# A change to a kernel

A Trainium2 kernel in Tile for eight cores. Each change is traced through the code before it is run; then its result is given, and at the end why.

## The inputs

From the reference program:

~~~python
D_MODEL = 1024
BATCH = 1
SEQ = 512
DEPTH = 2
DEC_BATCH = 1
DEC_SEQ = 256
PAST_LEN = 128
D_MIX = D_MODEL
N_GROUPS = 4
W_GROUP = D_MIX // N_GROUPS
H_A = 4
NOPE_A = 64
ROPE_A = 32
V_A = W_GROUP // H_A
Q_LORA = 192
KV_LORA = 128
H_B = 4
DK_B = 32
DV_B = W_GROUP // H_B
W_C = W_GROUP
H_C = 4
BW_C = W_C // H_C
CONV_W = 4
CONV_PAD_L = CONV_W // 2
LRU_C = 8.0
H_D = 4
KV_H_D = 2
HD_D = W_GROUP // H_D
GRID_W = 64
ROPE_THETA = 500000.0
ROPE_FRAC = 4
MLA_ROPE_THETA = 10000.0
AXIAL_THETA = 10000.0
Q_BLOCK = 128
EPS = 1e-6
IN_SIZES = (Q_LORA, KV_LORA, ROPE_A, W_GROUP,
            H_B * 2 * DK_B, H_B * 2 * DK_B, H_B * DV_B, W_GROUP,
            W_C, W_GROUP,
            H_D * HD_D, KV_H_D * HD_D, KV_H_D * HD_D, W_GROUP)
N_IN = sum(IN_SIZES)
kernel_name = 'hybrid_hymba_encoder_two_groups'
~~~

The reference program's inputs, by name, type and shape, before any split over the cores:

~~~text
x_prompt: bfloat16 [1, 512, 1024]
x_sample: bfloat16 [1, 256, 1024]
c_prompt: bfloat16 [1, 1024]
c_sample: bfloat16 [1, 1024]
ada_w: bfloat16 [2, 1024, 3072]
ada_b: bfloat16 [2, 3072]
norm_g: bfloat16 [2, 1024]
w_in: bfloat16 [2, 1024, 2912]
mla_q_norm: bfloat16 [2, 192]
mla_w_uq: bfloat16 [2, 192, 384]
mla_kv_norm: bfloat16 [2, 128]
mla_w_ukv: bfloat16 [2, 128, 512]
diff_lambda: bfloat16 [2, 4, 32]
diff_subln: bfloat16 [2, 64]
lru_conv_w: bfloat16 [2, 4, 256]
lru_conv_b: bfloat16 [2, 256]
lru_wa: bfloat16 [2, 2, 4, 64, 64]
lru_ba: bfloat16 [2, 2, 256]
lru_wx: bfloat16 [2, 2, 4, 64, 64]
lru_bx: bfloat16 [2, 2, 256]
lru_lambda: bfloat16 [2, 2, 256]
gqa_q_norm: bfloat16 [2, 64]
gqa_k_norm: bfloat16 [2, 64]
w_out: bfloat16 [2, 1024, 1024]
final_norm: bfloat16 [1024]
~~~

## The kernel

This version passes the check below. Parts that the changes do not touch are left out, as marked.

~~~python
import math
import numpy as np
import ml_dtypes
import concourse.bass as bass
from concourse import mybir
AF = mybir.ActivationFunctionType
ALU = mybir.AluOpType
AX = mybir.AxisListType
BF = mybir.dt.bfloat16
F16 = mybir.dt.float16
F32 = mybir.dt.float32
F32R = mybir.dt.float32r
# ... lines 13 to 71 left out
    def add(self, name, eng, dur, deps, fn, alloc=(), uses=(), lat=0.0, rel=0.0, bias=0.0):
        assert name not in self.t, name
        self.t[name] = dict(eng=eng, dur=dur, deps=list(deps), fn=fn, alloc=list(alloc), uses=list(uses), lat=lat, rel=rel, bias=bias)
        self.order.append(name)
        return name
# ... lines 77 to 147 left out
def kernel(tc, ins, outs):
    nc = tc.nc
    V, S, G, T, Y = nc.vector, nc.scalar, nc.gpsimd, nc.tensor, nc.sync
# ... lines 151 to 158 left out
    with tc.sbuf_pool(name="one", bufs=1) as P1, tc.sbuf_pool(name="wk", bufs=1) as PW, tc.psum_pool(name="ps", bufs=1) as PP, tc.manual_schedule(engines={mybir.EngineType.SP, mybir.EngineType.Pool}):
        NB = {"z": 4, "u": 2, "x": 2}
        def ps(shape, dt=F32, name="pst"):
            if name[0] == "z" or name in ("smaj", "convps", "gateps", "xo"):
                tag = "z"
            elif name in ("latps", "qps", "kvps", "qkps", "vps", "ptps", "xps", "ogp", "vecT", "vec2T", "yp", "xcp"):
                tag = "u"
            else:
                tag = "x"
            return PP.tile(shape, dt, name=name, tag=tag, bufs=NB[tag])
        def rsqrt_steps(v, shape, tag):
            y = PW.tile(shape, F32, name="rq_y", tag="rqy" + tag)
            t = PW.tile(shape, F32, name="rq_t", tag="rqt" + tag)
            st = [lambda: V.tensor_scalar(y[:].bitcast(I32), v[:].bitcast(I32), -0.5, 1597463007.0, op0=ALU.mult, op1=ALU.add)]
            for _ in range(2):
                st.append(lambda: V.scalar_tensor_tensor(t[:], y[:], -0.5, y[:], op0=ALU.mult, op1=ALU.mult))
                st.append(lambda: V.tensor_mul(t[:], t[:], v[:]))
                st.append(lambda: V.scalar_tensor_tensor(y[:], t[:], 1.5, y[:], op0=ALU.add, op1=ALU.mult))
# ... lines 177 to 182 left out
        pid = Y.partition_id()
        vec = P1.tile([46, 128], BF, name="vec")
        vec2 = P1.tile([20, 128], BF, name="vec2")
        V.memset(vec2[:], 0.0)
        xin = P1.tile([96, 1024], BF, name="xin")
        con = P1.tile([128, 512], BF, name="con")
        Y.dma_start(out=vec[0:8], in_=ins["c_prompt"].rearrange("o (k p) -> (o k) p", p=128))
        S.dma_start(out=vec[8:16], in_=ins["c_sample"].rearrange("o (k p) -> (o k) p", p=128))
        Y.dma_start(out=con[:], in_=con_d[:])
# ... lines 192 to 202 stand in the diff
            "g4": (512, [(1120, 1376), (1632, 1888)]),
            "g3": (512, [(2144, 2656)]),
            "g5": (512, [(352, 608), (1376, 1632)]),
            "g6": (512, [(1888, 2144), (2656, 2912)]),
        }
        def load_g(l, names, Q):
            w = ins["w_in"][l].rearrange("(k p) d -> p k d", p=128)
            out = {}
            for name in names:
                width, parts = GR[name]
                t = P1.tile([128, 8, width], BF, name=f"w_{name}_{l}", tag="w_" + name)
                o = 0
                for a, b in parts:
                    Q.dma_start(out=t[:, :, o:o + b - a], in_=w[:, :, a:b])
# ... lines 217 to 228 stand in the diff
        bro = P1.tile([96, 640], BF, name="bro")
        sel = P1.tile([64, 128], F32, name="sel")
        gwb = P1.tile([64, 2, 4, 32], BF, name="gwb")
        scr = P1.tile([1, 16], F16, name="scr")
        scf = P1.tile([1, 16], F32, name="scf")
        idb = con[:, 0:128]
# ... lines 235 to 240 left out
        vecT_ps = ps([128, 46], BF, "vecT")
        T.transpose(vecT_ps[:], vec[:], idb[0:46, 0:46])
# ... lines 243 to 245 left out
        S.activation(cth[:], vecT[:, 0:16], AF.Tanh, scale=0.5)
        csl = P1.tile([128, 16], F32, name="csl")
        V.scalar_tensor_tensor(csl[:], cth[:], 1.0, vecT[:, 0:16], op0=ALU.add, op1=ALU.mult)
# ... lines 249 to 264 left out
        MA = {}
# ... lines 266 to 271 left out
        def mod_add(l, mp):
            mine = P1.tile([128, 3, 2], F32, name=f"modm{l}")
# ... lines 274 to 277 left out
        def mod_ag(l, mine):
            allm = P1.tile([128, 8, 6], F32, name=f"mod{l}")
            MA[l] = allm
            with tc.collective(replica_groups=RG, shared_outs=[allm[:]], sems=1) as cc:
                (r,) = cc.sems
                inc = cc.remote_dma_broadcast_einops(allm[:], mine[:].rearrange("p a b -> p (a b)"), remote_sem=r, repeat="R p f -> S p R f")
                cc.wait_inc(r, inc, acquire=[allm[:]])
        def mod_fin(l):
            allm = MA[l]
            m = allm[:].rearrange("p r (i c) -> p (r i) c", c=2)
            gs = P1.tile([128, 8, 2], F32, name=f"gs{l}")
            V.scalar_tensor_tensor(gs[:], m[:, 8:16, :], 1.0, bc(vecT[:, 16 + 8 * l:24 + 8 * l], 2, 2), op0=ALU.add, op1=ALU.mult)
            gate = P1.tile([128, 8, 2], F32, name=f"gate{l}")
            V.tensor_scalar_mul(gate[:], m[:, 16:24, :], 0.5)
            mods[l] = (gs, m[:, 0:8, :], gate, allm)
        sBq = P1.tile([96, 8, 192], F16, name="sBq")
        sBv = P1.tile([96, 8, 128], F16, name="sBv")
        sAq = P1.tile([96, 8, 192], F32, name="sAq")
        sAv = P1.tile([96, 8, 64], F16, name="sAv")
        V.memset(sAq[:, 4:8, :], 0.0)
        PR = [{}, {}]
        def params_lat():
            vp2 = ps([128, 20], BF, "vec2T")
            T.transpose(vp2[:], vec2[:], idb[0:20, 0:20])
            v2 = P1.tile([128, 20], F32, name="vec2Ts")
# ... lines 303 to 312 left out
        def params_d(l):
# ... lines 314 to 326 left out
        def params_lam(l):
            p = PR[l]
            lam_init = 0.8 - 0.6 * math.exp(-0.3 * l)
            p["subln"] = P1.tile([96, 64], F32, name=f"subln{l}")
            V.tensor_scalar_mul(p["subln"][:], bro[:, 256 + 64 * l:320 + 64 * l], 1.0 - lam_init)
            lv = bro[:, 384 + 128 * l:512 + 128 * l].rearrange("p (a b) -> p a b", a=4)
            lp = PW.tile([96, 2, 32], F32, name="lam_p", tag="lamp")
            V.tensor_mul(lp[:], lv[:, 0::2, :], lv[:, 1::2, :])
            p["ls"] = PW.tile([96, 2], F32, name="lam_s", tag=f"lams{l}")
            V.tensor_reduce(p["ls"][:], lp[:], axis=AX.X, op=ALU.add)
        def params_lam2(l):
            p = PR[l]
            p["le"] = PW.tile([96, 2], F32, name="lam_e", tag=f"lame{l}")
            S.activation(p["le"][:], p["ls"][:], AF.Exp)
# ... lines 341 to 345 left out
        def params_conv(l, v2):
# ... lines 347 to 356 left out
        def stats_rs():
            sp_ = ps([128, 96], F32, "ssx")
            for h in range(2):
                sq = PW.tile([128, 4, 96], F32R, name="sqx", tag=f"sqx{h}")
                S.activation(sq[:], xT[:, 4 * h:4 * h + 4], AF.Square)
                for k in range(4):
                    T.matmul(sp_[:], ones[:], sq[:, k, :], start=(h + k == 0), stop=(h == 1 and k == 3))
            v = PW.tile([128, 96], F32, name="vx", tag="vx")
            V.tensor_scalar(v[:], sp_[:], 1.0 / 1024, EPS, op0=ALU.mult, op1=ALU.add)
            return rsqrt(v, [128, 96], "x")
        def a2a(items):
            with tc.collective(replica_groups=RG, shared_outs=[d[:] for d, s, pt in items], sems=len(items)) as cc:
                incs = []
                for i, (d, s, pt) in enumerate(items):
                    incs.append(cc.remote_dma_broadcast_einops(d[:], s[:], remote_sem=cc.sems[i], rearrange=pt))
                for i, (d, s, pt) in enumerate(items):
                    cc.wait_inc(cc.sems[i], incs[i], acquire=[d[:]])
        TR = [(0, 64), (64, 96)]
# ... lines 375 to 381 stand in the diff
        Y.dma_start(out=vec2[6:8, 0:64], in_=ins["lru_ba"].rearrange("l d c -> l (d c)"))
        Y.dma_start(out=vec2[6:8, 64:128], in_=ins["lru_bx"].rearrange("l d c -> l (d c)"))
# ... lines 384 to 408 stand in the diff
            P = Plan({"z": 4, "u": 2, "x": 2, "Psb": 3, "PT": 3})
            B = {}
            add = P.add
            def rel(nm):
                return REL[nm] if l == 0 else 0.0
            def chain(base, v, shape, tag, deps, dur, out):
# ... lines 415 to 419 left out
                    st[0]()
                names.append(add(f"{base}0", "DVE", dur, deps, first, lat=0.05))
# ... lines 422 to 427 stand in the diff
                    S.activation(B[f"sq{h}"][:], xT[:, 4 * h:4 * h + 4], AF.Square)
                add(f"sq{h}", "ACT", 0.41, [], f)
            def f(h):
                if h == 0:
                    B["ssx"] = ps([128, 96], F32, "ssx")
                for k in range(4):
                    T.matmul(B["ssx"][:], ones[:], B[f"sq{h}"][:, k, :], start=(h + k == 0), stop=(h == 1 and k == 3))
            add("ssx0", "PE", 0.3, ["sq0"], lambda: f_ssx(0), alloc=[("x", "ssx")])
            f_ssx = f
            add("ssx1", "PE", 0.3, ["sq1", "ssx0"], lambda: f_ssx(1), uses=["ssx"])
            def f():
                B["vx"] = PW.tile([128, 96], F32, name="vx", tag="vx")
                V.tensor_scalar(B["vx"][:], B["ssx"][:], 1.0 / 1024, EPS, op0=ALU.mult, op1=ALU.add)
            add("vx", "DVE", 0.17, ["ssx1"], f, uses=["ssx"], lat=0.05)
# ... lines 442 to 486 left out
                    def f(i=i, ks=ks):
                        if first and i == 0:
                            B[key] = zt(name)
                        zmm(B[key], name, a, b, ks, lo=lo, start=start, stop=stop)
# ... lines 491 to 496 left out
            z1d = zgroup("z1", "g1", 0, 352, True, False, False, True, e)
            e = zgroup("z2", "g2", 0, 512, False, True, True, False, None)
            z2d = zgroup("z2", "g2", 0, 512, True, False, False, True, e)
# ... lines 500 to 503 left out
            def f():
                junk = PW.tile([96, 320], BF, name="junk", tag="junk")
                B["ssl"] = PW.tile([96, 2], F32, name="ssl", tag="ssl")
                S.activation(junk[:, 0:192], B["z1"][:, 0:192], AF.Square, scale=192 ** -0.5, accum_out=B["ssl"][:, 0:1])
                S.activation(junk[:, 192:320], B["z1"][:, 192:320], AF.Square, scale=128 ** -0.5, accum_out=B["ssl"][:, 1:2])
            add("lsq", "ACT", 0.55, [z1d], f, uses=["z1"])
            def f():
                B["vl"] = PW.tile([96, 2], F32, name="vl", tag="vl")
                V.tensor_scalar_add(B["vl"][:], B["ssl"][:], EPS)
            add("vl", "DVE", 0.07, ["lsq"], f, lat=0.05)
            rld = chain("rsl", lambda: B["vl"], [96, 2], "l", ["vl"], 0.07, "rl")
            def f():
                B["lat"] = PW.tile([96, 320], F32, name="lat", tag="lat", bufs=1)
                S.activation(B["lat"][:, 0:192], B["z1"][:, 0:192], AF.Copy, scale=B["rl"][:, 0:1])
            add("latq", "ACT", 0.3, [rld], f, uses=["z1"])
            add("latk", "DVE", 0.26, [rld, "latq"], lambda: V.tensor_scalar_mul(B["lat"][:, 192:320], B["z1"][:, 192:320], B["rl"][:, 1:2]), uses=["z1"])
            def h2(ap):
                return ap.rearrange("p (h i) -> p h i", h=2)
            def f():
                B["tk"] = PW.tile([96, 32], F32, name="tk", tag="tk")
                B["uk"] = PW.tile([96, 32], F32, name="uk", tag="uk")
# ... lines 525 to 531 stand in the diff
                B["lt"] = lt
                T.transpose(lt[0:96, 0, :], lat[:, 0:96], ident[0:96, 0:96])
                T.transpose(lt[0:96, 1, :], lat[:, 96:192], ident[0:96, 0:96])
                T.transpose(lt[:, 2, :], lat[:, 192:320], ident[0:96, 0:96])
                B["lth"] = PW.tile([128, 3, 96], F16, name="lth", tag="lth")
                B["ltl"] = PW.tile([128, 3, 96], F16, name="ltl", tag="ltl")
            add("latT", "PE", 0.35, ["latk"], f, alloc=[("u", "lt")])
# ... lines 539 to 545 stand in the diff
                    S.activation(B["lth"][0:n, c, :], B["lt"][0:n, c, :], AF.Copy, scale=p["qg"][c] if c < 2 else p["kvg"])
                def f2(c=c, n=n):
                    V.scalar_tensor_tensor(B["ltl"][0:n, c, :], B["lt"][0:n, c, :], p["qg"][c] if c < 2 else p["kvg"], B["lth"][0:n, c, :], op0=ALU.mult, op1=ALU.subtract)
                add(f"lth{c}", "ACT", 0.22, ["latT"] + (["plat"] if l == 0 else []), f1, uses=["lt"])
                add(f"ltl{c}", "DVE", 0.23, [f"lth{c}"], f2, uses=["lt"])
            def f():
                B["qp"] = ps([96, 512], F32, "qps")
                for i, lx in enumerate((B["lth"], B["ltl"])):
                    for c in range(2):
                        T.matmul(B["qp"][:, 0:384], lx[0:96, c, :], wuq[:, 2 * l + c, :], start=(i + c == 0), stop=(i + c == 2))
            add("uq", "PE", 0.8, ["ltl0", "ltl1"], f, alloc=[("u", "qp")])
            def f():
                B["kvp"] = ps([96, 512], F32, "kvps")
                for i, lx in enumerate((B["lth"], B["ltl"])):
                    T.matmul(B["kvp"][:], lx[:, 2, :], wukv[:, l, :], start=(i == 0), stop=(i == 1))
            add("ukv", "PE", 0.53, ["ltl2"], f, alloc=[("u", "kvp")])
            def zv():
                return B["z2"][:].rearrange("p (m d) -> p m d", d=32)
            def f():
                B["tB"] = PW.tile([96, 2, 8, 8], F32, name="tB", tag="tB")
                B["uB"] = PW.tile([96, 2, 8, 8], F32, name="uB", tag="uB")
                B["qkB"] = PW.tile([96, 16, 32], F32, name="qkB", tag="qkB")
# ... lines 568 to 574 stand in the diff
                S.copy(B["qkB"][:, 8:16, 8:32], zv()[:, 8:16, 8:32])
            add("passB", "ACT", 0.42, ["ropB"], f, uses=["z2"])
            slots = sBq[:].rearrange("p s (a d) -> p a s d", a=6)
# ... lines 578 to 580 left out
            add("loB", "DVE", 0.6, ["hiB"], lambda: V.tensor_sub(slots[:, 1::4], qk2(), slots[:, 0::3]))
            add("hi2B", "POOL", 0.55, ["hiB"], lambda: G.tensor_copy(slots[:, 2:5:2], slots[:, 0::3]))
            sv = sBv[:].rearrange("p (h m) f -> p h m f", m=2)
            add("vB", "ACT", 0.48, [z4d], lambda: S.copy(sv[:, :, :, 0:64], bc(B["z4"][:, 0:256].rearrange("p (h d) -> p h d", h=4), 2, 2)), uses=["z4"])
# ... lines 585 to 591 stand in the diff
                return B["kvp"][:].rearrange("p (h d) -> p h d", h=4)
            def f():
                B["tA"] = PW.tile([96, 4, 32], F32, name="tA", tag="tA")
                B["uA"] = PW.tile([96, 4, 32], F32, name="uA", tag="uA")
                V.tensor_mul(B["tA"][:].rearrange("p n (h i) -> p n h i", h=2), q4()[:, :, 64:96].rearrange("p n (h i) -> p n h i", h=2)[:, :, ::-1, :], bc(h2(tok[:, 32:64]), 1, 4))
                V.tensor_mul(B["uA"][:], q4()[:, :, 64:96], bc(tok[:, 0:32], 1, 4))
            add("ropA", "DVE", 0.4, ["uq"], f, uses=["qp"])
            add("addA", "DVE", 0.2, ["ropA"], lambda: V.tensor_add(sAq[:, 0:4, 64:96], B["uA"][:], B["tA"][:]))
            add("qnA", "ACT", 0.26, ["ropA"], lambda: S.copy(sAq[:, 0:4, 0:64], q4()[:, :, 0:64]), uses=["qp"])
            def f():
                S.copy(sAq[:, 0:4, 96:160], k4()[:, :, 0:64])
                S.copy(sAv[:, 0:4, :], k4()[:, :, 64:128])
            add("kvA", "ACT", 0.53, ["ukv"], f, uses=["kvp"])
            def zd():
# ... lines 606 to 612 stand in the diff
            def f():
                B["sqd"] = PW.tile([96, 6, 64], F32, name="sqd", tag="sqd")
                S.activation(B["sqd"][:], zd(), AF.Square, scale=0.125)
            add("sqd", "ACT", 0.37, [e], f, uses=["z3"])
            def f():
                B["vd"] = PW.tile([96, 6], F32, name="vd", tag="vd")
                V.tensor_reduce(B["vd"][:], B["sqd"][:], axis=AX.X, op=ALU.add)
            add("vd", "DVE", 0.47, ["sqd"], f)
            add("vde", "DVE", 0.07, ["vd"], lambda: V.tensor_scalar_add(B["vd"][:], B["vd"][:], EPS), lat=0.05)
            rdd = chain("rsd", lambda: B["vd"], [96, 6], "d", ["vde"], 0.07, "rd")
            def f():
                B["uD"] = PW.tile([96, 6, 64], F32, name="uD", tag="uD")
                V.tensor_mul(B["uD"][:], zd(), p["DC"][:])
# ... lines 626 to 628 left out
            def f():
                B["tD"] = PW.tile([96, 6, 64], F32, name="tD", tag="tD")
                for ax in range(2):
                    V.tensor_mul(hv(B["tD"], ax), hv(zd(), ax)[:, :, ::-1, :], hv(p["DS"], ax))
            add("tD", "DVE", 0.54, ["sqd"] + e2, f, uses=["z3"])
            add("addD", "DVE", 0.47, ["uD", "tD"], lambda: V.tensor_add(B["uD"][:], B["uD"][:], B["tD"][:]))
            add("qD", "DVE", 0.34, ["addD", rdd], lambda: V.tensor_mul(sAq[:, 4:8, 0:64], B["uD"][:, 0:4], bc(B["rd"][:, 0:4], 2, 64)))
            add("kD", "DVE", 0.34, ["addD", rdd], lambda: V.tensor_mul(sAq[:, 4:8, 96:160].rearrange("p (g r) d -> p g r d", r=2), bc(B["uD"][:, 4:6], 2, 2), bc(bc(B["rd"][:, 4:6], 2, 2), 3, 64)))
            add("vD", "ACT", 0.26, [z3d], lambda: S.copy(sAv[:, 4:8, :].rearrange("p (g r) d -> p g r d", r=2), bc(B["z3"][:, 384:512].rearrange("p (g d) -> p g d", g=2), 2, 2)), uses=["z3"])
# ... lines 638 to 646 stand in the diff
                    B["sp"] = sp
                add("softplus", "ACT", 2.6, ["plat"], f)
                def f():
                    B["ns"] = P1.tile([64, 2], F32, name="ns")
                    B["sp4"] = P1.tile([64, 2], F32, name="sp4")
                    V.tensor_scalar_mul(B["ns"][:], B["sp"][:], -4.0)
                    V.tensor_scalar_mul(B["sp4"][:], B["sp"][:], 4.0)
                    for i in range(2):
                        PR[i]["ns"] = B["ns"][:, i:i + 1]
# ... lines 656 to 666 stand in the diff
            gt = P1.tile([96, 1024], F32, name=f"gt{l}", tag="gt")
            gtv = gt[:].rearrange("p (h d) -> p h d", d=64)
            for nm, o0 in (("g5", 0), ("g6", 512)):
                last = zgroup("z" + nm, nm, 0, 512, False, True, True, True, None)
                def f1(nm=nm):
                    B["t" + nm] = PW.tile([96, 512], F16, name="gth", tag="gth" + nm)
                    S.activation(B["t" + nm][:], B["z" + nm][:], AF.Tanh, scale=0.5)
                def f2(nm=nm, o0=o0):
                    V.scalar_tensor_tensor(gt[:, o0:o0 + 512], B["t" + nm][:], 1.0, B["z" + nm][:], op0=ALU.add, op1=ALU.mult)
# ... lines 676 to 678 left out
            add("gsub", "POOL", 0.68, ["gmg5"] + plam, lambda: G.tensor_mul(gbv, gbv, bc(p["subln"][:], 1, 4)))
            def prep_v(m, rv, eng, dep):
                def f1():
                    B["vt" + m] = PW.tile([128, 6, 64], F16, name=f"vt{m}", tag=f"vt{m}", bufs=1)
                    vp = ps([128, 6, 64], F32, "vps")
# ... lines 684 to 735 left out
            def attention(m, pairs, qkdeps):
# ... lines 737 to 739 left out
                for j in range(6):
                    a, b, nch, c0 = geo(j)
                    nq = 8 * (b - a)
                    def fS(j=j, a=a, b=b, nq=nq):
# ... lines 744 to 746 left out
                        for i, (q_, k_) in enumerate(pr_):
                            T.matmul(sp_[:, 0:nq], q_[:, j * 128:(j + 1) * 128], k_[:].rearrange("p (r t) -> p r t", r=8)[:, :, a:b], start=(i == 0), stop=(i == len(pr_) - 1))
                    def fM(j=j, nq=nq):
                        V.tensor_reduce(B["nm" + m][:, j:j + 1], B[f"S{m}{j}"][:, 0:nq], axis=AX.X, op=ALU.max, negate=True)
                    def fE(j=j, nq=nq):
                        B[f"P{m}{j}"] = PW.tile([128, 512], F16, name="P" + m, tag="Psb", bufs=3)
                        S.activation(B[f"P{m}{j}"][:, 0:nq], B[f"S{m}{j}"][:, 0:nq], AF.Exp, bias=B["nm" + m][:, j:j + 1], accum_out=B["sm" + m][:, j:j + 1])
                    def fT(j=j, nch=nch):
                        B[f"T{m}{j}"] = ps([128, 4, 128], F16, "ptps")
                        for c in range(nch):
                            T.transpose(B[f"T{m}{j}"][:, c, :], B[f"P{m}{j}"][:, c * 128:(c + 1) * 128], idh[:])
                    def fP(j=j, nch=nch):
                        B[f"PT{m}{j}"] = PW.tile([128, 4, 128], F16, name="PT" + m, tag="PTsb", bufs=3)
                        V.tensor_copy(B[f"PT{m}{j}"][:, 0:nch], B[f"T{m}{j}"][:, 0:nch])
                    def fV(j=j, nch=nch, c0=c0):
                        if j == 0:
                            B["op" + m] = ps([128, 6, 64], F32, "opv" + m)
                        for c in range(nch):
                            T.matmul(B["op" + m][:, j, :], B[f"PT{m}{j}"][:, c, :], B["vt" + m][:, c0 + c, :], start=(c == 0), stop=(c == nch - 1))
                    half = 1.0 if j < 4 else 0.55
# ... lines 767 to 773 stand in the diff
                def f():
                    B["rec" + m] = PW.tile([128, 6], F32, name=f"rec{m}", tag=f"rec{m}")
                    V.reciprocal(B["rec" + m][:], B["sm" + m][:])
# ... lines 777 to 783 stand in the diff
            def f():
                B["xcT"] = PW.tile([64, 776], F32R, name="xcT", tag="xcT", bufs=1)
                for a, b in ((0, 2), (514, 518), (774, 776)):
                    G.memset(B["xcT"][:, a:b].bitcast(F32), 0.0)
            add("xc0", "POOL", 0.1, [], f)
            def f():
                B["xcp"] = ps([64, 8, 96], F16, "xcp")
                for r in range(8):
                    T.transpose(B["xcp"][:, r, :], rBv[:, r, 64:128], idh[0:96, 0:96])
            add("xcp", "PE", 0.5, ["a2aB"], f, alloc=[("u", "xcp")])
            add("xce0", "ACT", 0.48, ["xcp", "xc0"], lambda: S.copy(B["xcT"][:, 2:514].rearrange("p (r t) -> p r t", r=8), B["xcp"][:, :, 0:64]), uses=["xcp"])
            add("xce1", "ACT", 0.26, ["xcp", "xc0"], lambda: S.copy(B["xcT"][:, 518:774].rearrange("p (r t) -> p r t", r=8), B["xcp"][:, :, 64:96]), uses=["xcp"])
            X2 = PW.tile([128, 768], F32R, name="X2", tag="X2", bufs=1)
            TT = PW.tile([128, 768], F32, name="TT", tag="TT", bufs=1)
            Hc = PW.tile([128, 768], F32, name="cA", tag="cA", bufs=1)
            thc = PW.tile([128, 768], F32, name="cT", tag="cT", bufs=1)
            va = PW.tile([128, 768], F32, name="cV", tag="cV", bufs=1)
            ix = PW.tile([128, 768], F32, name="cI", tag="cI", bufs=1)
            hs = PW.tile([128, 768], F16, name="hs", tag="hs", bufs=1)
            oc = PW.tile([96, 8, 32], F16, name="oc", tag="oc", bufs=1)
            rC = PW.tile([96, 8, 32], F16, name="rC", tag="rC", bufs=1)
            for i, (o, n, off) in enumerate(((0, 512, 0), (512, 256, 516))):
                def f1(i=i, o=o, n=n, off=off):
                    B[f"cp{i}"] = ps([128, 512], F32, "convps")
                    for j in range(4):
                        T.matmul(B[f"cp{i}"][:, 0:n], p["conv"][:, j, :], B["xcT"][:, off + j:off + j + n], start=(j == 0), stop=(j == 3))
                def f2(i=i, o=o, n=n):
                    S.activation(X2[:, o:o + n], B[f"cp{i}"][:, 0:n], AF.Identity, bias=p["convb"][:])
                def f3(i=i, o=o, n=n):
                    B[f"gp{i}"] = ps([128, 512], F32, "gateps")
                    T.matmul(B[f"gp{i}"][:, 0:n], p["gw"][:].rearrange("p w o -> p (w o)"), X2[0:64, o:o + n], start=True, stop=True)
                def f4(i=i, o=o, n=n):
                    S.activation(TT[:, o:o + n], B[f"gp{i}"][:, 0:n], AF.Tanh, bias=p["gb"], scale=0.5)
                h_ = n / 512.0
                add(f"cv{i}", "PE", 1.1 * h_, [f"xce{i}"] + pconv, f1, alloc=[("z", f"cp{i}")])
                add(f"cx{i}", "ACT", 0.57 * h_ + 0.05, [f"cv{i}"], f2, uses=[f"cp{i}"])
                add(f"cg{i}", "PE", 0.3 * h_, [f"cx{i}"], f3, alloc=[("z", f"gp{i}")])
                add(f"ct{i}", "ACT", 0.57 * h_ + 0.05, [f"cg{i}"], f4, uses=[f"gp{i}"])
# ... lines 822 to 828 stand in the diff
                for q0, cc_ in ((64, (0, 512)), (96, (511, 767))):
# ... lines 830 to 836 stand in the diff
            def f():
                B["hp"] = ps([64, 2, 8, 32], F32, "hp")
                for r in range(8):
                    T.matmul(B["hp"][:, 0, r, :], hs[hi, r * 64:r * 64 + 64], hsum[hi], start=True, stop=True)
                for r in range(8):
                    T.matmul(B["hp"][0:32, 1, r, :], hs[hi, 512 + r * 32:512 + r * 32 + 32], hsum[hi], start=True, stop=True)
            add("hp", "PE", 0.6, ["sc0", "sc1"], f, alloc=[("x", "hp")])
            def f():
# ... lines 845 to 851 stand in the diff
                B["dB"] = PW.tile([96, 4, 64], F32, name="dB", tag="dB")
                V.scalar_tensor_tensor(B["dB"][:], B["rOB"][:, 1::2], p["nlam"][:], B["rOB"][:, 0::2], op0=ALU.mult, op1=ALU.add)
            add("dB", "DVE", 0.4, ["backB"] + plam, f)
            def f():
                B["sqB"] = PW.tile([96, 4, 64], F32, name="sqB", tag="sqB")
                S.activation(B["sqB"][:], B["dB"][:], AF.Square, scale=0.125)
            add("sqB", "ACT", 0.31, ["dB"], f)
            def f():
                B["vB"] = PW.tile([96, 4], F32, name="vB", tag="vB")
                V.tensor_reduce(B["vB"][:], B["sqB"][:], axis=AX.X, op=ALU.add)
            add("vBr", "DVE", 0.34, ["sqB"], f)
            add("vBe", "DVE", 0.07, ["vBr"], lambda: V.tensor_scalar_add(B["vB"][:], B["vB"][:], EPS), lat=0.05)
            rbd = chain("rsb", lambda: B["vB"], [96, 4], "b", ["vBe"], 0.07, "rB")
            add("dBg", "POOL", 0.68, ["sqB", "gsub"], lambda: G.tensor_mul(B["dB"][:], B["dB"][:], gtv[:, 4:8, :]))
            add("ogB", "DVE", 0.33, ["dBg", rbd], lambda: V.tensor_mul(ogv[:, 4:8, :], B["dB"][:], bc(B["rB"][:], 2, 64)))
# ... lines 867 to 873 stand in the diff
                    for i, k in enumerate(ks):
                        T.transpose(B["gp" + nm + "o"][:, i, :], og[:, k * 128:(k + 1) * 128], idh[0:96, 0:96])
# ... lines 876 to 878 left out
                add("ogp" + nm, "PE", 0.35, dep, f1, alloc=[("u", "ogp" + nm)])
                add("ogT" + nm, "DVE", 0.27, ["ogp" + nm], f2, uses=["ogp" + nm])
                for hf_ in range(2):
                    def f3(hf_=hf_, ks=ks, nm=nm):
                        if nm == "1":
                            B[f"xp{hf_}"] = ps([128, 4, 96], F32, "xo")
                        xp = B[f"xp{hf_}"]
                        for d in range(4):
                            dc = hf_ * 4 + d
                            for i, k in enumerate(ks):
                                T.matmul(xp[:, d, :], W["wo"][:, k, dc * 128:(dc + 1) * 128], B["ogT" + nm][:, i, :], start=(nm == "1" and d == 0 and i == 0), stop=(nm == "2" and d == 3 and i == 3))
                    add(f"pj{nm}{hf_}", "PE", 0.9, ["ogT" + nm] + wod + ([f"pj1{hf_}"] if nm == "2" else []) + (["fin" + "A"] if nm == "1" else []), f3, alloc=[("z", f"xp{hf_}")] if nm == "1" else [], uses=[f"xp{hf_}"] if nm == "2" else [])
            for hf_ in range(2):
                def f(hf_=hf_):
                    xp = B[f"xp{hf_}"]
                    gate = mods[l][2]
                    tmp = PW.tile([128, 4, 96], F32, name="xtmp", tag="xtmp")
                    for c, (a, b) in enumerate(TR):
                        V.tensor_mul(tmp[:, :, a:b], xp[:, :, a:b], bc(gate[:, hf_ * 4:hf_ * 4 + 4, c], 2, b - a))
                    V.tensor_add(xT[:, hf_ * 4:hf_ * 4 + 4, :], xT[:, hf_ * 4:hf_ * 4 + 4, :], tmp[:])
                add(f"xup{hf_}", "DVE", 1.1, [f"pj2{hf_}"], f, uses=[f"xp{hf_}"])
            if l == 0:
                def f():
                    B["mp"] = mod_mm(1)
                add("modm", "PE", 1.2, ["ldmid"], f, alloc=[("x", "modps")])
# ... lines 904 to 915 stand in the diff
        yn = PW.tile([128, 8, 96], F32, name="yn", tag="cT")
        V.tensor_mul(yn[:], xT[:], bc(rs[:], 1, 8))
        V.tensor_mul(yT[:], yn[:], bc(vecT[:, 32:40], 2, 96))
        yp = ps([96, 8, 128], BF, "yp")
        for k in range(8):
            T.transpose(yp[:, k, :], yT[:, k, :], idb[:])
        yo = P1.tile([96, 1024], BF, name="yo")
        V.tensor_copy(yo[:], yp[:].rearrange("p a b -> p (a b)"))
        gat = P1.tile([128, 8, 1024], BF, name="gat", tag="w_out")[0:96]
        with tc.collective(replica_groups=RG, shared_outs=[gat], sems=1) as cc:
            (r,) = cc.sems
            inc = cc.remote_dma_broadcast_einops(gat, yo[:], remote_sem=r, repeat="R p f -> S p R f")
            cc.wait_inc(r, inc, acquire=[gat])
        Y.dma_start(out=outs[0][0].rearrange("(r p) f -> p r f", p=64), in_=gat[0:64])
        Y.dma_start(out=outs[1][0].rearrange("(r p) f -> p r f", p=32), in_=gat[64:96])
~~~

## The check

Each version is built for the chip and then run in the instruction-level simulator with its race detector on. The run must end, and the outputs must be finite and agree with the reference within bounds. A version can fail by a data race, a semaphore race, a deadlock, NaN or inf, wrong values, a read of memory that it has not written, or a refusal by the build. The simulator fills memory that was never written with NaN and refuses most reads of bytes that still belong to an earlier tile. Tile gives a tile its slot at its first write; tiles of one tag take their slots in the order in which the code first writes them, while other ready work may be reordered; a deadlock over slots is found when the kernel is built.

## Change 1, to the kernel above

~~~diff
--- before.py
+++ after.py
@@ -192,11 +192,11 @@
         S.dma_start(out=vec[16:32], in_=ins["norm_g"].rearrange("l (k p) -> (l k) p", p=128))
         S.dma_start(out=vec[32:40], in_=ins["final_norm"].rearrange("(k p) -> k p", p=128))
         S.dma_start(out=vec[40:46], in_=ins["ada_b"].rearrange("l (k p) -> (l k) p", p=128))
+        Y.dma_start(out=xin[0:64], in_=ins["x_prompt"][0])
+        Y.dma_start(out=xin[64:96], in_=ins["x_sample"][0])
         ada = []
         ada.append(P1.tile([128, 8, 384], BF, name="ada0", tag="ada"))
         Y.dma_start(out=ada[0][:], in_=ins["ada_w"][0].rearrange("(k p) d -> p k d", p=128))
-        Y.dma_start(out=xin[0:64], in_=ins["x_prompt"][0])
-        Y.dma_start(out=xin[64:96], in_=ins["x_sample"][0])
         GR = {
             "g1": (352, [(0, 352)]),
             "g2": (512, [(608, 1120)]),
@@ -217,12 +217,19 @@
                     o += b - a
                 out[name] = t
             return out
+        def load_g2():
+            t = P1.tile([128, 8, 512], BF, name="w_g2_0", tag="w_g2")
+            w = ins["w_in"][0].rearrange("(k p) d -> p k d", p=128)
+            WT[0]["g2"] = t
+            return [lambda h=h: Y.dma_start(out=t[:, 4 * h:4 * h + 4, :], in_=w[:, 4 * h:4 * h + 4, 608:1120]) for h in range(2)]
         def load_wo(l, Q):
             t = P1.tile([128, 8, 1024], BF, name=f"w_out_{l}", tag="w_out")
             Q.dma_start(out=t[:], in_=ins["w_out"][l].rearrange("(k p) d -> p k d", p=128))
             return t
         WT = [{}, {}]
         WT[0].update(load_g(0, ["g1"], Y))
+        g2parts = load_g2()
+        g2parts[0]()
         tok = P1.tile([96, 224], F32, name="tok")
         wuq = P1.tile([96, 4, 384], BF, name="wuq")
         wukv = P1.tile([128, 2, 512], BF, name="wukv")
@@ -375,7 +382,7 @@
         mod_ag(0, mod_add(0, mod_mm(0)))
         mod_fin(0)
         Y.dma_start(out=scf[:, 0:6], in_=mods[0][3][0:1, 0, :])
-        WT[0].update(load_g(0, ["g2"], Y))
+        g2parts[1]()
         Y.dma_start(out=tok[:], in_=tok_d[bass.ds(pid, 1)].rearrange("o p f -> (o p) f"))
         Y.dma_start(out=vec2[0:2], in_=ins["mla_kv_norm"][:])
         Y.dma_start(out=vec2[2:6, 0:96], in_=ins["mla_q_norm"].rearrange("l (c p) -> (l c) p", p=96))
@@ -384,25 +391,26 @@
         Y.dma_start(out=vec2[8:10, 0:64], in_=ins["lru_lambda"].rearrange("l d c -> l (d c)"))
         Y.dma_start(out=vec2[10:18, 0:64], in_=ins["lru_conv_w"].rearrange("l j c -> (l j) c"))
         Y.dma_start(out=vec2[18:20, 0:64], in_=ins["lru_conv_b"][:])
-        Y.dma_start(out=wuq[:], in_=ins["mla_w_uq"].rearrange("l (c p) n -> p (l c) n", p=96))
-        Y.dma_start(out=wukv[:], in_=ins["mla_w_ukv"].rearrange("l p n -> p l n"))
-        WT[0].update(load_g(0, ["g4"], Y))
         Y.dma_start(out=bro[:, 0:128], in_=ins["gqa_q_norm"].rearrange("l d -> (l d)").partition_broadcast(96))
         Y.dma_start(out=bro[:, 128:256], in_=ins["gqa_k_norm"].rearrange("l d -> (l d)").partition_broadcast(96))
-        WT[0].update(load_g(0, ["g3"], Y))
         Y.dma_start(out=bro[:, 256:384], in_=ins["diff_subln"].rearrange("l d -> (l d)").partition_broadcast(96))
         Y.dma_start(out=bro[:, 384:640], in_=ins["diff_lambda"].rearrange("l a b -> (l a b)").partition_broadcast(96))
         Y.dma_start(out=sel[:], in_=sel_d[bass.ds(pid % 2, 1)].rearrange("o p f -> (o p) f"))
         Y.dma_start(out=gwb[:, 0], in_=ins["lru_wa"][:, :, 0].rearrange("l d i o -> i (l d) o"))
         Y.dma_start(out=gwb[:, 1], in_=ins["lru_wx"][:, :, 0].rearrange("l d i o -> i (l d) o"))
-        WT[0].update(load_g(0, ["g5", "g6"], Y))
+        WT[0].update(load_g(0, ["g4"], Y))
+        Y.dma_start(out=wuq[:], in_=ins["mla_w_uq"].rearrange("l (c p) n -> p (l c) n", p=96))
+        Y.dma_start(out=wukv[:], in_=ins["mla_w_ukv"].rearrange("l p n -> p l n"))
+        WT[0].update(load_g(0, ["g3", "g5", "g6"], Y))
         LD = {}
         def load_mid():
             Y.dma_start(out=scr[:], in_=LD["rAv"][0:1, 0, 0:16])
             ada.append(P1.tile([128, 8, 384], BF, name="ada1", tag="ada"))
             Y.dma_start(out=ada[1][:], in_=ins["ada_w"][1].rearrange("(k p) d -> p k d", p=128))
+        def load_wo0():
+            Y.dma_start(out=scf[:, 0:6], in_=MA[1][0:1, 0, :])
             WT[0]["wo"] = load_wo(0, Y)
-        REL = {"g1": 0.0, "g2": 3.0, "g4": 8.5, "g3": 12.0, "g5": 16.0, "g6": 19.0}
+        REL = {"g1": 3.0, "g2": 7.5, "g4": 12.0, "g3": 16.8, "g5": 20.0, "g6": 23.2}
         for l in range(2):
             p = PR[l]
             W = WT[l]
@@ -422,6 +430,12 @@
                 for i in range(1, 7):
                     names.append(add(f"{base}{i}", "DVE", dur, [names[-1]], lambda i=i: B[out + "_st"][i](), lat=0.05))
                 return names[-1]
+            def warm(i):
+                if i == 0:
+                    B["wm"] = ps([128, 512], F32, "warm")
+                T.matmul(B["wm"][:], con[:, 0:128], con[:], start=True, stop=True)
+            for i in range(11):
+                add(f"warm{i}", "PE", 0.3, ["warm0"] if i else [], lambda i=i: warm(i), alloc=[("x", "wm")] if i == 0 else [], uses=["wm"] if i else [], bias=-100.0)
             for h in range(2):
                 def f(h=h):
                     B[f"sq{h}"] = PW.tile([128, 4, 96], F32R, name="sqx", tag=f"sqx{h}")
@@ -525,7 +539,7 @@
                 V.tensor_mul(h2(B["tk"][:]), h2(B["z1"][:, 320:352])[:, ::-1, :], h2(tok[:, 32:64]))
                 V.tensor_mul(B["uk"][:], B["z1"][:, 320:352], tok[:, 0:32])
                 V.tensor_add(sAq[:, 0:4, 160:192], bc(B["uk"][:], 1, 4), bc(B["tk"][:], 1, 4))
-            add("kr", "DVE", 0.5, [z1d], f, uses=["z1"], rel=3.5 if l == 0 else 0.0)
+            add("kr", "DVE", 0.5, [z1d], f, uses=["z1"], rel=8.0 if l == 0 else 0.0)
             def f():
                 lat = B["lat"]
                 lt = ps([128, 3, 96], F32, "latps")
@@ -539,7 +553,7 @@
             if l == 0:
                 def f():
                     B["v2"] = params_lat()
-                add("plat", "DVE", 0.5, [], f, alloc=[("u", "v2T")], rel=5.5)
+                add("plat", "DVE", 0.5, [], f, alloc=[("u", "v2T")], rel=9.0)
             for c in range(3):
                 n = 96 if c < 2 else 128
                 def f1(c=c, n=n):
@@ -568,7 +582,7 @@
                 for g in range(2):
                     V.tensor_mul(B["tB"][:, g].rearrange("p m (h i) -> p m h i", h=2), zv()[:, g * 8:g * 8 + 8, 0:8].rearrange("p m (h i) -> p m h i", h=2)[:, :, ::-1, :], bc(h2(tok[:, 80 + 8 * g:88 + 8 * g]), 1, 8))
                 V.tensor_mul(B["uB"][:], zv()[:, :, 0:8].rearrange("p (g m) d -> p g m d", g=2), bc(tok[:, 64:80].rearrange("p (g d) -> p g d", g=2), 2, 8))
-            add("ropB", "DVE", 0.48, [z2d], f, uses=["z2"])
+            add("ropB", "DVE", 0.48, [z2d], f, uses=["z2"], rel=8.0 if l == 0 else 0.0)
             add("addB", "DVE", 0.2, ["ropB"], lambda: V.tensor_add(B["qkB"][:, :, 0:8], B["uB"][:].rearrange("p g m d -> p (g m) d"), B["tB"][:].rearrange("p g m d -> p (g m) d")))
             def f():
                 S.activation(B["qkB"][:, 0:8, 8:32], zv()[:, 0:8, 8:32], AF.Copy, scale=32 ** -0.5)
@@ -585,7 +599,7 @@
             add("xcB", "DVE", 0.6, [z4d], lambda: V.tensor_copy(sv[:, :, :, 64:128], bc(B["z4"][:, 256:512].rearrange("p (h d) -> p h d", h=4), 2, 2)), uses=["z4"])
             rBq = PW.tile([96, 8, 192], F16, name="rBq", tag="rBq", bufs=1)
             rBv = PW.tile([96, 8, 128], F16, name="rBv", tag="rBv", bufs=1)
-            add("a2aB", "POOL", 0.6, ["loB", "hi2B", "vB", "xcB"], lambda: a2a([(rBv, sBv, "R p S f -> S p R f"), (rBq, sBq, "R p S f -> S p R f")]), lat=2.0)
+            add("a2aB", "POOL", 2.2, ["loB", "hi2B", "vB", "xcB"], lambda: a2a([(rBv, sBv, "R p S f -> S p R f"), (rBq, sBq, "R p S f -> S p R f")]))
             def q4():
                 return B["qp"][:, 0:384].rearrange("p (h d) -> p h d", h=4)
             def k4():
@@ -606,7 +620,7 @@
                 return B["z3"][:, 0:384].rearrange("p (h d) -> p h d", h=6)
             e = "z3_0_l3"
             if l == 0:
-                add("pd0", "DVE", 1.2, [], lambda: params_d(0), rel=13.5)
+                add("pd0", "DVE", 1.2, [], lambda: params_d(0), rel=9.6)
                 e2 = ["pd0"]
             else:
                 e2 = []
@@ -638,9 +652,9 @@
             rAq = PW.tile([96, 8, 192], F32, name="rAq", tag="rAq", bufs=1)
             rAv = PW.tile([96, 8, 64], F16, name="rAv", tag="rAv", bufs=1)
             LD["rAv"] = rAv
-            add("a2aA", "POOL", 0.6, ["kr", "addA", "qnA", "kvA", "qD", "kD", "vD"], lambda: a2a([(rAq, sAq, "R p S f -> S p R f"), (rAv, sAv, "R p S f -> S p R f")]), lat=2.4)
+            add("a2aA", "POOL", 2.6, ["kr", "addA", "qnA", "kvA", "qD", "kD", "vD"], lambda: a2a([(rAq, sAq, "R p S f -> S p R f"), (rAv, sAv, "R p S f -> S p R f")]))
             if l == 0:
-                add("ldmid", "SP", 0.5, ["a2aA"], load_mid, lat=9.0)
+                add("ldmid", "SP", 0.5, ["a2aA"], load_mid, lat=4.0)
                 def f():
                     sp = P1.tile([64, 2], F32, name="sp")
                     S.activation(sp[:], B["v2"][0:64, 8:10], AF.Softplus, scale=-1.0)
@@ -656,11 +670,11 @@
                         PR[i]["sp4"] = B["sp4"][:, i:i + 1]
                 add("sps", "DVE", 0.14, ["softplus"], f)
                 for i in range(2):
-                    add(f"prc{i}", "DVE", 1.0, ["plat"], lambda i=i: params_conv(i, B["v2"]), alloc=[("x", f"cb{i}")], rel=14.0)
-                    add(f"prl{i}", "DVE", 0.5, [], lambda i=i: params_lam(i), rel=14.0)
-                    add(f"pre{i}", "ACT", 0.1, [f"prl{i}"], lambda i=i: params_lam2(i))
+                    add(f"prc{i}", "DVE", 1.0, ["plat"], lambda i=i: params_conv(i, B["v2"]), alloc=[("x", f"cb{i}")], rel=9.6)
+                    add(f"prl{i}", "DVE", 0.5, [], lambda i=i: params_lam(i), rel=9.6)
+                    add(f"pre{i}", "ACT", 0.1, [f"prl{i}", "softplus"], lambda i=i: params_lam2(i))
                     add(f"prn{i}", "DVE", 0.13, [f"pre{i}"], lambda i=i: params_lam3(i))
-                add("pd1", "DVE", 1.2, [], lambda: params_d(1), rel=14.0)
+                add("pd1", "DVE", 1.2, [], lambda: params_d(1), rel=9.6)
                 pconv, plam = ["prc0"], ["prn0"]
             else:
                 pconv, plam = [], []
@@ -767,7 +781,7 @@
                     prevS = [f"S{m}{j - 1}"] if j else []
                     add(f"S{m}{j}", "PE", (0.3 if m == "B" else 0.9) * half, qkdeps + prevS, fS, alloc=[("z", f"S{m}{j}")])
                     add(f"M{m}{j}", "DVE", 0.6 * half, [f"S{m}{j}"], fM, uses=[f"S{m}{j}"])
-                    add(f"E{m}{j}", "ACT", 0.6 * half, [f"M{m}{j}"], fE, uses=[f"S{m}{j}"], alloc=[("Psb", f"P{m}{j}")])
+                    add(f"E{m}{j}", "ACT", 0.6 * half, [f"M{m}{j}"] + (["csr"] if m == "A" else []), fE, uses=[f"S{m}{j}"], alloc=[("Psb", f"P{m}{j}")])
                     add(f"T{m}{j}", "PE", 0.4 * half, [f"E{m}{j}"], fT, alloc=[("u", f"T{m}{j}")], uses=[f"P{m}{j}"])
                     add(f"P{m}{j}", "DVE", 0.33 * half, [f"T{m}{j}"], fP, uses=[f"T{m}{j}"], alloc=[("PT", f"PT{m}{j}")])
                     add(f"V{m}{j}", "PE", 0.25 * half, [f"P{m}{j}", "vt" + m] + ([f"V{m}{j - 1}"] if j else []), fV, uses=[f"PT{m}{j}"] + ([] if j == 0 else ["op" + m]), alloc=[("x", "op" + m)] if j == 0 else [])
@@ -777,7 +791,7 @@
                 add("rec" + m, "DVE", 0.1, [f"E{m}5"], f)
                 add("fin" + m, "DVE", 0.47, ["rec" + m, f"V{m}5"], lambda: V.tensor_mul(B["o" + m][:], B["op" + m][:], bc(B["rec" + m][:], 2, 64)), uses=["op" + m])
                 B["rO" + m] = PW.tile([96, 8, 64], F16, name="rO" + m, tag="rO" + m, bufs=1)
-                add("back" + m, "POOL", 0.3, ["fin" + m], lambda: a2a([(B["rO" + m], B["o" + m], "R (S a) j f -> S (j a) R f")]), lat=1.5)
+                add("back" + m, "POOL", 1.3, ["fin" + m], lambda: a2a([(B["rO" + m], B["o" + m], "R (S a) j f -> S (j a) R f")]))
             attention("B", lambda: [(B["qkBT0"], B["qkBT1"])], ["evB0", "evB1"])
             attention("A", lambda: [(B["Ah0"], B["Ah1"]), (B["Al0"], B["Ah1"]), (B["Ah0"], B["Al1"])], [f"loA{i}{g}" for i in range(2) for g in range(2)])
             hi = slice(64, 128)
@@ -822,7 +836,10 @@
             spd = ["sps"] if l == 0 else []
             add("cH", "ACT", 0.92, ["ct0", "ct1"] + spd, lambda: S.activation(Hc[hi], TT[0:64], AF.Exp, scale=p["ns"], bias=p["ns"]))
             add("cth", "ACT", 0.92, ["ct0", "ct1"] + spd, lambda: S.activation(thc[hi], TT[0:64], AF.Tanh, scale=p["sp4"], bias=p["sp4"]))
-            add("cix", "DVE", 0.87, ["ct0", "ct1"], lambda: V.scalar_tensor_tensor(ix[hi], TT[hi], 1.0, X2[hi].bitcast(F32), op0=ALU.add, op1=ALU.mult))
+            def f():
+                G.tensor_mul(ix[hi], TT[hi], X2[hi].bitcast(F32))
+                G.tensor_add(ix[hi], ix[hi], X2[hi].bitcast(F32))
+            add("cix", "POOL", 3.5, ["ct0", "ct1", "csq"], f)
             add("csq", "POOL", 1.76, ["cH"], lambda: G.tensor_mul(va[hi], Hc[hi], Hc[hi]))
             add("cva", "DVE", 0.87, ["csq", "cth"], lambda: V.scalar_tensor_tensor(va[hi], va[hi], 1.0, thc[hi], op0=ALU.add, op1=ALU.mult))
             def f():
@@ -830,7 +847,7 @@
                     for c in cc_:
                         G.memset(Hc[q0:q0 + 32, c:c + 1], 0.0)
             add("cz", "POOL", 0.15, ["csq"], f)
-            add("csr", "ACT", 3.3, ["cva"], lambda: S.activation(va[hi], va[hi], AF.Sqrt, scale=0.25))
+            add("csr", "ACT", 3.3, ["cva", "EB5", "thg6", "thg5"], lambda: S.activation(va[hi], va[hi], AF.Sqrt, scale=0.25))
             add("cmu", "DVE", 0.87, ["csr", "cix"], lambda: V.tensor_mul(ix[hi], ix[hi], va[hi]))
             add("sc0", "DVE", 1.65, ["cmu", "cz"], lambda: V.tensor_tensor_scan(hs[64:96], Hc[64:96], ix[64:96], 0.0, ALU.mult, ALU.add))
             add("sc1", "DVE", 1.65, ["cmu", "cz"], lambda: V.tensor_tensor_scan(hs[96:128, ::-1], Hc[96:128, ::-1], ix[96:128, ::-1], 0.0, ALU.mult, ALU.add))
@@ -845,7 +862,7 @@
                 S.copy(oc[0:64], B["hp"][:, 0])
                 S.copy(oc[64:96], B["hp"][0:32, 1])
             add("oc", "ACT", 0.55, ["hp"], f, uses=["hp"])
-            add("backC", "POOL", 0.3, ["oc"], lambda: a2a([(rC, oc, "R p S f -> S p R f")]), lat=1.5)
+            add("backC", "POOL", 1.2, ["oc"], lambda: a2a([(rC, oc, "R p S f -> S p R f")]))
             og = PW.tile([96, 1024], F16, name="og", tag="og", bufs=1)
             ogv = og[:].rearrange("p (h d) -> p h d", d=64)
             def f():
@@ -867,7 +884,7 @@
             add("ogC", "DVE", 0.33, ["backC", "gmg6"], lambda: V.tensor_mul(og[:, 512:768], rC[:].rearrange("p a b -> p (a b)"), gt[:, 512:768]))
             add("ogA", "DVE", 0.33, ["backA", "gmg5"], lambda: V.tensor_mul(ogv[:, 0:4, :], B["rOA"][:, 0:4], gtv[:, 0:4, :]))
             add("ogD", "DVE", 0.33, ["backA", "gmg6"], lambda: V.tensor_mul(ogv[:, 12:16, :], B["rOA"][:, 4:8], gtv[:, 12:16, :]))
-            wod = ["ldmid"] if l == 0 else []
+            wod = ["ldwo"] if l == 0 else []
             for nm, ks, dep in (("1", (2, 3, 4, 5), ["ogB", "ogC"]), ("2", (0, 1, 6, 7), ["ogA", "ogD"])):
                 def f1(ks=ks, nm=nm):
                     B["gp" + nm + "o"] = ps([128, 4, 96], F16, "ogp")
@@ -904,12 +921,17 @@
                 def f():
                     B["mine"] = mod_add(1, B["mp"])
                 add("moda", "DVE", 0.2, ["modm"], f, uses=["modps"])
-                add("modg", "POOL", 0.3, ["moda", "backA"], lambda: mod_ag(1, B["mine"]), lat=1.5)
-                add("modf", "DVE", 0.2, ["modg", "ogT2"], lambda: mod_fin(1))
+                add("modg", "POOL", 1.3, ["moda"], lambda: mod_ag(1, B["mine"]))
+                add("ldwo", "SP", 0.5, ["modg"], load_wo0, lat=8.0)
+                add("modf", "DVE", 0.2, ["modg", "backA"], lambda: mod_fin(1))
             with tc.manual_schedule(engines={mybir.EngineType.PE, mybir.EngineType.DVE, mybir.EngineType.Activation}):
                 P.run()
             if l == 0:
-                WT[1].update(load_g(1, ["g1", "g2", "g4", "g3", "g5", "g6"], Y))
+                WT[1].update(load_g(1, ["g1", "g2"], Y))
+                Y.dma_start(out=scr[:], in_=B["rOB"][0:1, 0, 0:16])
+                WT[1].update(load_g(1, ["g4"], Y))
+                Y.dma_start(out=scr[:], in_=B["rOA"][0:1, 0, 0:16])
+                WT[1].update(load_g(1, ["g3", "g5", "g6"], Y))
                 WT[1]["wo"] = load_wo(1, Y)
         rs = stats_rs()
         yT = P1.tile([128, 8, 96], BF, name="yT")
~~~

### Trace

1. The hunks, in order.
   - The `xin` loads move ahead of `ada0`.
   - `load_g2` is new and fills tag `w_g2` in two halves. `g2parts[0]()` runs early, and `g2parts[1]()` replaces the old g2 load.
   - The loads of `wuq`, `wukv`, `bro`, `sel`, `gwb`, g4, g3, g5 and g6 are reordered on SP.
   - `load_mid` loses the `w_out` load. `load_wo0` reads `MA[1]` into `scf`, then loads `w_out`.
   - The `REL`, `rel`, duration and `lat` values change.
   - Eleven `warm` matmuls go into one PSUM tile of tag "x".
   - `pre{i}` gains `softplus`; E of A gains `csr`; `csr` gains `EB5`, `thg6` and `thg5`.
   - `cix` moves to GpSimd as two operations, after `csq`.
   - `wod` becomes `ldwo`. `modg` loses `backA`, and `modf` waits on `backA` instead of `ogT2`.
   - Layer 1 loads are split by two small reads of `rOB` and `rOA` into `scr`.

2. Is g2 complete? `t` is [128, 8, 512] bf16. For h=0 the DMA writes `t[:, 0:4, :]` from columns 608:1120, and for h=1 it writes `t[:, 4:8, :]`. 1120-608 is 512, and GR lists `"g2": (512, [(608, 1120)])`. All eight k blocks are therefore written. `WT[0]["g2"] = t` is set inside `load_g2()`, which is called after `WT = [{}, {}]`. Both lambdas run before the layer loop. `h=h` binds the halves separately. The layer 1 tile uses the same tag and is written only after P.run of layer 0. Closed.

3. Can a reordered load be read too early? All moved loads are still traced before `for l in range(2)`, so every reader comes after its writer in the trace and gets a data dependency. The `rel` figures only steer the plan. The `vec2` rows are still loaded before `plat`. Closed.

4. Are the warm matmuls legal? `con` is [128, 512] bf16, filled by `Y.dma_start(out=con[:], ...)`. The stationary operand is `con[:, 0:128]` and the moving operand `con[:]` has N=512. The output is [128, 512] F32, 2048 bytes, exactly one bank. The Trainium skill (PSUM) limits one matmul output to one bank of 512 fp32, so it fits. The name "warm" starts with w and is in neither list, so it takes tag "x" with two slots, matching `alloc=[("x", "wm")]`.
   Trips: warm0 creates the tile and writes it; warm5 and warm10 overwrite with `start=True`. Nothing reads it. Its `first_mm` clears bits only in its own bank, and two live tiles never share a bank. After warm10 the plan has no further user, so the slot can return for `ssx`, `cb0` and so on. The warm tasks wait for nothing beyond warm0, so the slot cannot be held for ever. `warm` and `B` belong to the same layer when run, since `P.run()` is inside the loop.

5. Is `cix` on GpSimd right? The first operation gives ix = TT*X2 on 64:128, the second adds X2. The result is (TT+1)*X2, the old formula. `ix`, `TT` and `X2` are PW tiles in SBUF, so the ban on PSUM for GpSimd does not bite. The in-place add reads partitions the same core wrote; the dependency on `ix` is tracked as well. `cmu` still waits on `cix` before reading. Does anything overwrite X2 or TT meanwhile? Their layer 1 tiles have the same tags with bufs=1, and slot release covers the GpSimd readers. Closed.

6. Do the new edges form a cycle? `csr` needs `cva` (from csq, cth), `EB5` and the gate tanhs. `EB5` comes from attention B, and the `csr` condition is added only for m == "A". The gate chains start from z groups. No predecessor of `csr` is an A task by these edges. `cix` needs `csq`, from `cH`, from `ct0` and `ct1`. No cycle.
   Three names are used before they are added: `csq`, `csr` and `ldwo`. The printed `add` only stores `deps=list(deps)`, with an assertion on duplicate names alone. How P.run resolves them is left out, as are the add lines that create `thg5` and `thg6`.

7. Can PSUM slots close a cycle instead? SA0 to SA3 may hold all four "z" slots until `csr`, because E of A frees them. `csr` needs z slots for z2, z4, cp0, cp1, gp0, gp1, SB0 to SB5, zg5 and zg6. If four A scores went first, the plan would stop.
   In layer 0 zg6 has REL 23.2, while g3 has 16.8 and is followed by the D chain, a 2.6 `a2aA`, then the transposes and splits that end in `loA`. That puts SA0 later than the gates' start. The conv follows `a2aB`, which needs only g2 and g4 (12.0), well before `a2aA`. SB is likewise fed by `a2aB`. In layer 1 all rel are 0, but `a2aA` still needs the longer A and D chains, and `a2aB` needs less. Possible on some order, not shown on the likely one. The choice rule in P.run is left out, so this stays a residual risk.

8. Is `w_out` ready? `W["wo"]` is set by `load_wo0` in `ldwo`, and every `pj` lists `wod = ["ldwo"]` in layer 0. `ldwo` depends on `modg`, which sets `MA[1]`, whose `allm` the collective fills. `MA[1][0:1, 0, :]` is six F32 values into `scf[:, 0:6]`, same dtype. `modg` needs `moda`, then `modm`, `ldmid`, `a2aA`: nothing from `pj`. No loop through SP.

9. Does moving `modg` ahead of `backA` harm? `mod_ag` runs on GpSimd in the plan's order, the same program on each core. `mod1` and `modm1` are own tiles with no earlier readers. `modf` writes `gs1` and `gate1`, while `xup` in layer 0 reads `mods[0]`. `mods[1]` is set within the layer 0 plan, before layer 1. Closed.

10. The `scr` reads: `rOB` and `rOA` are F16 [96, 8, 64]; `[0:1, 0, 0:16]` is [1, 16] F16, equal to `scr`. Both were filled by `back` collectives before. SP waits behind them, and those collectives wait on no layer 1 load. The layer 1 `rOB` tile must wait for this SP read; Tile's release covers it, and it does not depend on layer 1 work. Closed.

11. SBUF growth: no new SBUF tile shape appears. PSUM tags stay 4+2+2 = 8 banks.

12. No fault is certain in the printed lines. The riskiest new access is the pair of GpSimd operations on `ix`, closed by `add("cmu", "DVE", 0.87, ["csr", "cix"], ...)`. The remaining risk is a slot deadlock over "z" from `csr` gating E of A, which the dependence of B and conv on the earlier `a2aB` makes unlikely. A pass is expected.

Verdict before the run: it passes the check (chance of passing: 76 in 100).

### Result

The version read memory that it had not written, or went out of bounds.

~~~text
concourse.bass_interp.WorkerFailure: Worker process crashed during simulation: 1 (exit code 1), 2 (exit code 1), 3 (exit code 1), 4 (exit code 1), 5 (exit code 1), 6 (exit code 1), 7 (exit code 1), 8 (exit code 1)
Worker 1 raised RuntimeError: Attempt to read data for sbuf tensor smB_248 (id: 51) accessed memory that's partially uninitialized
(The other workers' errors are in this exception's `raised`, and on stderr.)
~~~

## Trying a fix

The message names `smB`, a tensor in SBUF of which a read found a part never written; it gives no column. Each `E{m}{j}` writes one column, `accum_out=B["sm" + m][:, j:j + 1]`, and `rec` reads all six through `V.reciprocal(B["rec" + m][:], B["sm" + m][:])`, yet waits only on `E{m}5`. Only the scores are chained, by `prevS`; M and E are not. The change makes `csr` wait on `EB5`, so `MB5` and `EB5` now head a long chain through `cmu`, the scans and `hp`, which `EB4` does not. The plan likely emits `EB5`, then `recB`, before an earlier E, so a column is still empty and Tile sees no writer to order. `rec` has to wait on all six E tasks. Naming them there states what it reads, mends A in the same line and leaves the other edges alone, where chaining E would change more of the order.

~~~diff
--- before.py
+++ after.py
@@ -789,5 +789,5 @@
                     B["rec" + m] = PW.tile([128, 6], F32, name=f"rec{m}", tag=f"rec{m}")
                     V.reciprocal(B["rec" + m][:], B["sm" + m][:])
-                add("rec" + m, "DVE", 0.1, [f"E{m}5"], f)
+                add("rec" + m, "DVE", 0.1, [f"E{m}{j}" for j in range(6)], f)
                 add("fin" + m, "DVE", 0.47, ["rec" + m, f"V{m}5"], lambda: V.tensor_mul(B["o" + m][:], B["op" + m][:], bc(B["rec" + m][:], 2, 64)), uses=["op" + m])
                 B["rO" + m] = PW.tile([96, 8, 64], F16, name="rO" + m, tag="rO" + m, bufs=1)
~~~

All six columns of `sm` are now written in the trace before the reciprocal reads them, in both attentions and both layers. No tile or slot is added, and no cycle can form, because `fin` already waits on every E through the V chain. The build already got past slot allocation with this plan, and the tails of the E tasks are longer through T, P and V, so the order should barely move. A second fault hidden behind this one remains possible. Chance of passing: 86 in 100.

The patched version passed the check.

The run confirms that listing all six E tasks as predecessors of `rec` cures the fault; by the code these edges ask for no order beyond what the read needs. It was not run on a chip. "Only the scores are chained" is false: V is too, by `V{m}{j - 1}`. That `recB` was emitted before some E of B is borne out, since the patch changes only these edges; that the new `csr` edge on `EB5` caused this order is inferred, since `P.run()` is left out. Nothing of the change is given up.

## Why change 1 failed

A task that reads what several tasks wrote must be emitted after every one of them, because Tile orders a read only behind writes that stand earlier in the emitted code. `add` stores just the edges it is given. In the passing kernel the edge of `rec` was equally weak; only the emitted order, with `rec` after all six E tasks, protected it.

On a chip. The chip would be harmed (not run): the code emits the read before the write, so `fin` multiplies by the reciprocal of stale bytes.

The trace in hindsight. Step 6 fell short. What it says of the new `csr` edges holds, but it closed them with "No cycle" and "`EB5` comes from attention B". That tests whether an order exists, not which unstated order the old edges relied on. Step 3 likewise said that the `rel` figures "only steer the plan", without asking whether the plan's edges cover every read.

No step visited `add("rec" + m, "DVE", 0.1, [f"E{m}5"], f)`, and the trace never asked whether EB5 stands for the whole loop. The printed E edges hold no `E{m}{j-1}`, so it does not. The V chain guards `fin`, not `rec`. One edge list changed in the patched version, and it is this one.

Step 12 ranked a deadlock over "z" as the remaining risk. A slot deadlock is found when the kernel is built, and the failing version reached the simulator, so that risk did not come true. Step 12 also named the pair of GpSimd operations on `ix` as the riskiest new access; the patched version keeps that pair and passes.

To carry over. When a change can move the emitted order of a hand-planned schedule, check that the edges of each task that reads several tasks' outputs lead back, directly or through other tasks, to every writer.
